# A change to a kernel

A Trainium2 kernel in Tile for eight cores. Each change is traced through the code before it is run; then its result is given, and at the end why.

## The inputs

From the reference program:

~~~python
D_MODEL = 1024
BATCH = 1
SEQ = 1024
DEPTH = 2
ATTN_WIDTH = D_MODEL // 2
CONV_CHANNELS = D_MODEL - ATTN_WIDTH
V_HEAD_DIM = 64
N_HEADS = ATTN_WIDTH // V_HEAD_DIM
QK_NOPE_DIM = 64
QK_ROPE_DIM = 32
QK_HEAD_DIM = QK_NOPE_DIM + QK_ROPE_DIM
Q_LORA_RANK = 384
KV_LORA_RANK = 256
CONV_GROUPS = 8
CONV_KERNEL = 3
D_FF = 4 * D_MODEL
PLE_DIM = 256
ROPE_THETA = 10000.0
Q_BLOCK = 128
EPS = 1e-6
IN_SPLITS = (Q_LORA_RANK, KV_LORA_RANK, QK_ROPE_DIM, CONV_CHANNELS, CONV_CHANNELS, CONV_CHANNELS)
IN_WIDTH = sum(IN_SPLITS)
kernel_name = "hybrid_mla_shortconv_sandwich_encoder"
_drawn_inputs = setup_float32
def setup_float32(seed: int = 0) -> dict:
    key = jax.random.key(0)
    ks = jax.random.split(key, 24)
    f32 = jnp.float32
    def w(k, shape, fan_in):
        return jax.random.normal(k, shape, f32) * (fan_in ** -0.5)
    def gain(k, dim):
        return 1.0 + 0.02 * jax.random.normal(k, (DEPTH, dim), f32)
    return {
        "x": jax.random.normal(ks[0], (BATCH, SEQ, D_MODEL), f32),
        "p": jax.random.normal(ks[1], (DEPTH, BATCH, SEQ, PLE_DIM), f32),
        "g_pre_mix": gain(ks[2], D_MODEL),
        "w_in": w(ks[3], (DEPTH, D_MODEL, IN_WIDTH), D_MODEL),
        "g_q_a": gain(ks[4], Q_LORA_RANK),
        "w_q_b": w(ks[5], (DEPTH, Q_LORA_RANK, N_HEADS * QK_HEAD_DIM), Q_LORA_RANK),
        "g_kv_a": gain(ks[6], KV_LORA_RANK),
        "w_kv_b": w(ks[7], (DEPTH, KV_LORA_RANK, N_HEADS * (QK_NOPE_DIM + V_HEAD_DIM)), KV_LORA_RANK),
        "w_conv": w(ks[8], (DEPTH, CONV_KERNEL, CONV_CHANNELS), CONV_KERNEL),
        "g_attn_out": gain(ks[9], ATTN_WIDTH),
        "g_conv_out": gain(ks[10], CONV_CHANNELS),
        "w_out": w(ks[11], (DEPTH, ATTN_WIDTH + CONV_CHANNELS, D_MODEL), ATTN_WIDTH + CONV_CHANNELS),
        "g_post_mix": gain(ks[12], D_MODEL),
        "g_pre_mlp": gain(ks[13], D_MODEL),
        "w_mlp_up": w(ks[14], (DEPTH, D_MODEL, D_FF), D_MODEL),
        "w_mlp_down": w(ks[15], (DEPTH, D_FF, D_MODEL), D_FF),
        "g_post_mlp": gain(ks[16], D_MODEL),
        "g_pre_ple": gain(ks[17], D_MODEL),
        "w_ple_gate": w(ks[18], (DEPTH, D_MODEL, D_MODEL), D_MODEL),
        "w_ple_proj": w(ks[19], (DEPTH, PLE_DIM, D_MODEL), PLE_DIM),
        "g_post_ple": gain(ks[20], D_MODEL),
    }
def setup_float32(seed=0):
    import zlib
    import numpy as np
    out = dict(_drawn_inputs(seed))
    spreads = {}
    factors = {'g_q_a': 5.512,
     'g_kv_a': 3.125,
     'g_attn_out': 4.783,
     'g_conv_out': 5.129,
     'g_post_mix': 3.526,
     'g_pre_mlp': 3.687,
     'g_post_mlp': 4.165,
     'g_pre_ple': 8.0,
     'g_post_ple': 4.534}
    for name, (base, spread) in spreads.items():
        noise = np.random.default_rng([zlib.crc32(name.encode()), seed]).standard_normal(out[name].shape)
        drawn = base * np.exp(spread * noise) if base else spread * noise
        out[name] = __import__('jax').numpy.asarray(drawn.astype(out[name].dtype))
    for name, factor in factors.items():
        out[name] = (out[name] * factor).astype(out[name].dtype)
    return out
def setup_inputs():
    return {k: jnp.asarray(v).astype(jnp.bfloat16) for k, v in setup_float32(0).items()}
~~~

## The kernel

This version passes the check below.

~~~python
import numpy as np
import concourse.bass as bass
from concourse import mybir
from concourse.libnrt import PhysicalAddress
from concourse.replica_groups import get_dma_mask_from_physical, logical_to_physical_core_id
D, T, NC = 1024, 128, 8
FF = 4096
DEPTH = 2
EPS = 1e-6
BF = mybir.dt.bfloat16
HF = mybir.dt.float16
F32 = mybir.dt.float32
AF = mybir.ActivationFunctionType
ALU = mybir.AluOpType
AX = mybir.AxisListType
GROUPS = [list(range(8))]
NODE = 128
def peers(arm):
    base = arm.logical - arm.logical % 8
    node = arm.node_id_4 & 1
    me = logical_to_physical_core_id(arm.logical, node, trn_type="TRN2")
    out = []
    for r in range(8):
        ph = logical_to_physical_core_id(base + r, node, trn_type="TRN2")
        out.append((PhysicalAddress.from_phys(ph), get_dma_mask_from_physical(me, ph)))
    return arm.logical % 8, out
def input_shard_spec():
    m = ("core_a", "core_b", "hbm")
    return {"x": (None, m, None), "p": (None, None, m, None)}
def rope_matrix():
    half = 16
    inv = 1.0 / (10000.0 ** (np.arange(0, 32, 2, dtype=np.float32) / np.float32(32)))
    ang = np.arange(1024, dtype=np.float32)[:, None] * inv[None, :].astype(np.float32)
    cos, sin = np.cos(ang).T.astype(np.float32), np.sin(ang).T.astype(np.float32)
    m = np.ones((128, 1024), np.float32)
    m[64:80], m[80:96] = cos, cos
    m[96:112], m[112:128] = -sin, sin
    return np.ascontiguousarray(m.reshape(128, 8, 128).transpose(1, 0, 2)).reshape(1024, 128)
def kernel(tc, ins, outs):
    nc = tc.nc
    out = outs[0]
    V, S, G, PE = nc.vector, nc.scalar, nc.gpsimd, nc.tensor
    pid = nc.partition_id()
    rope_d = nc.inline_tensor(rope_matrix(), name="rope_tab")
    bd = np.zeros((128, 128), np.float16)
    bd[:64, :64] = 1.0
    bd[64:, 64:] = 1.0
    cst_d = nc.inline_tensor(np.concatenate([np.eye(128, dtype=np.float16), bd], 1), name="cst_tab")
    import contextlib
    es = contextlib.ExitStack()
    with es:
        cp = es.enter_context(tc.sbuf_pool(name="const", bufs=1))
        ap_ = es.enter_context(tc.sbuf_pool(name="act", bufs=1))
        wp = es.enter_context(tc.sbuf_pool(name="wts", bufs=1))
        pp = es.enter_context(tc.psum_pool(name="ps", bufs=1))
        turn = {"n": 0, "acc": 0}
        def b1(dt=F32, n=512):
            b = 2 + turn["n"] % 6
            turn["n"] += 1
            return pp.tile([128, n], dt, name="b1", tag="s%d" % b, bufs=1, offset=b * 2048)
        def b2(dt=F32, n=1024):
            turn["n"] += turn["n"] % 2
            b = 2 + turn["n"] % 6
            turn["n"] += 2
            return pp.tile([128, n], dt, name="b2", tag="d%d" % b, bufs=1, offset=b * 2048)
        def acc():
            b = turn["acc"] % 2
            turn["acc"] += 1
            return pp.tile([128, 512], F32, name="acc", tag="a%d" % b, bufs=1, offset=b * 2048)
        def tile(nm, shape, dt=F32, bufs=1, tag=None):
            return ap_.tile(list(shape), dt, name=nm, tag=tag or nm, bufs=bufs)
        S.preload_act_table_set("natural_log_exp_and_others")
        xin = tile("xin", [128, D], BF)
        nc.sync.dma_start(out=xin[:], in_=ins["x"][0])
        cst = cp.tile([128, 256], HF, name="cst")
        nc.scalar.dma_start(out=cst[:], in_=cst_d[:, :])
        identh, bdh = cst[:, 0:128], cst[:, 128:256]
        g1r = cp.tile([66, 128], BF, name="g1r")
        g2r = cp.tile([80, 128], BF, name="g2r")
        def rows(v):
            return v.flatten().rearrange("(c p) -> c p", p=128)
        offs1, offs2 = {}, {}
        o = 0
        for nm in ["g_pre_mix", "g_q_a", "g_kv_a", "w_conv", "g_attn_out", "g_conv_out"]:
            r = rows(ins[nm][:, :] if nm != "w_conv" else ins[nm][:, :, :])
            n = r.shape[0]
            nc.scalar.dma_start(out=g1r[o:o + n, :], in_=r)
            offs1[nm] = (o, n // 2)
            o += n
        rope = cp.tile([128, T], F32, name="rope")
        G.dma_start(out=rope[:], in_=rope_d[bass.ds(pid * 128, 128), :])
        pin = cp.tile([128, 2, 256], BF, name="pin")
        G.dma_start(out=pin[:], in_=ins["p"][:, 0].rearrange("l t c -> t l c"))
        o = 0
        for nm in ["g_post_mix", "g_pre_mlp", "g_post_mlp", "g_pre_ple", "g_post_ple"]:
            r = rows(ins[nm][:, :])
            n = r.shape[0]
            G.dma_start(out=g2r[o:o + n, :], in_=r)
            offs2[nm] = (o, n // 2)
            o += n
        ident = cp.tile([128, 128], BF, name="ident")
        V.tensor_copy(ident[:], identh)
        ones = cp.tile([128, 128], BF, name="ones")
        V.memset(ones[:], 1.0)
        epsc = cp.tile([128, 2], F32, name="epsc")
        V.memset(epsc[:, 0:1], EPS)
        V.memset(epsc[:, 1:2], 1.0)
        wkr = cp.tile([128, 2, 8, 128], BF, name="wkr")
        V.memset(wkr[:], 0.0)
        nmpad = cp.tile([128, 8, 128], HF, name="nmpad")
        V.memset(nmpad[:], 0.0)
        halr = cp.tile([128, 10, 8], HF, name="halr")
        V.memset(halr[:], 0.0)
        qkr = cp.tile([128, 8, 2, T], HF, name="qkr")
        V.memset(qkr[96:128], 0.0)
        V.memset(qkr[96:97, :, 1, :], 1.0)
        vr = cp.tile([128, 8, 72], HF, name="vr")
        V.memset(vr[:, :, 64:65], 1.0)
        loads = []
        def wload(dst, src):
            i = nc.sync.dma_start(out=dst, in_=src)
            if len(loads) >= 3:
                tc.add_manual_dep(
                    i.ins, loads[-3].ins.name,
                    mybir.DependencyInfo(mybir.DependencyClass.Sync, mybir.DependencyReason.DATA),
                    reason="bound the loads in flight")
            loads.append(i)
        NW = 10
        def wtile():
            return wp.tile([128, 4096], BF, name="w", tag="w", bufs=NW)
        def kcols(w, c0, n):
            return w[:, c0:c0 + n].rearrange("(k p) c -> p k c", p=128)
        def load_layer(l):
            w = {}
            w["lat"] = wp.tile([128, 8, 672], BF, name="wlat", tag="wlat", bufs=1)
            lsrc = kcols(ins["w_in"][l], 0, 672)
            for k in range(0, 8, 4):
                wload(w["lat"][:, k:k + 4], lsrc[:, k:k + 4])
            w["qraw"] = wp.tile([128, 3, 768], BF, name="wqraw", tag="wqraw", bufs=1)
            wload(w["qraw"][:], kcols(ins["w_q_b"][l], 0, 768))
            w["kv"] = wp.tile([128, 2, 1024], BF, name="wkv", tag="wkv", bufs=1)
            wload(w["kv"][:], kcols(ins["w_kv_b"][l], 0, 1024))
            def cols8(src, c0):
                t = wtile()
                v = t[:].rearrange("p (k c) -> p k c", k=8)
                sv = kcols(src, c0, 512)
                for k in range(0, 8, 4):
                    wload(v[:, k:k + 4], sv[:, k:k + 4])
                return v
            def rows4(src, r0):
                t = wtile()
                v = t[:].rearrange("p (k c) -> p k c", k=4)
                sv = src[r0:r0 + 512, :].rearrange("(k p) c -> p k c", p=128)
                for k in range(0, 4, 2):
                    wload(v[:, k:k + 2], sv[:, k:k + 2])
                return v
            w["gc"] = cols8(ins["w_in"][l], 672 + 512)
            w["ci"] = cols8(ins["w_in"][l], 672 + 1024)
            w["gb"] = cols8(ins["w_in"][l], 672)
            w["proj"] = wp.tile([128, 2, 1024], BF, name="wproj", tag="wproj", bufs=1)
            wload(w["proj"][:], kcols(ins["w_ple_proj"][l], 0, 1024))
            for half in (1, 0):
                w["out", half] = rows4(ins["w_out"][l], half * 512)
            for j in range(8):
                w["up", j] = cols8(ins["w_mlp_up"][l], j * 512)
                w["down", j] = rows4(ins["w_mlp_down"][l], j * 512)
            for j in range(2):
                w["gate", j] = cols8(ins["w_ple_gate"][l], j * 512)
            return w
        def to_cols(src, n, nm):
            ps = b1(BF, 1024)
            PE.transpose(ps[:, 0:n], src[0:n, :], ident[0:n, 0:n])
            dst = cp.tile([128, n], F32, name=nm)
            V.tensor_copy(dst[:], ps[:, 0:n])
            return dst
        xT = cp.tile([128, 8, T], F32, name="xT")
        ps = b1(BF, 1024)
        for c in range(8):
            PE.transpose(ps[:, c * 128:(c + 1) * 128], xin[:, c * 128:(c + 1) * 128], ident[:])
        psv = ps[:].rearrange("p (c t) -> p c t", c=8)
        H = [slice(0, 64), slice(64, 128)]
        V.tensor_copy(xT[:, :, H[0]], psv[:, :, H[0]])
        S.copy(xT[:, :, H[1]], psv[:, :, H[1]])
        gcols1 = to_cols(g1r, 66, "gcols1")
        gcols2 = None
        gprod = {}
        def gcolr(nm, l, c=0, n_=8):
            if nm in gprod:
                return gprod[nm][:, l, c:c + n_]
            t_, (o, n) = (gcols1, offs1[nm]) if nm in offs1 else (gcols2, offs2[nm])
            return t_[:, o + l * n + c:o + l * n + c + n_]
        def rb(r, n):
            return r.unsqueeze(1).broadcast_to([r.shape[0], n, r.shape[1]])
        def cb(g, t):
            return g.unsqueeze(2).broadcast_to([g.shape[0], g.shape[1], t])
        def ones_sum(ps, col, sq, c0, n, t):
            for c in range(n):
                PE.matmul(ps[:, col:col + t], ones[:], sq[:, c0 + c, :], start=(c == 0), stop=(c == n - 1))
        def rstd(dst, src, n, k=-0.5, eps=0):
            sz = src.shape[1]
            ln = tile("ln%d" % sz, [128, sz], bufs=1 if sz > 128 else 2)
            S.activation(ln[:], src, AF.Ln, scale=1.0 / n, bias=epsc[:, eps:eps + 1])
            S.activation(dst, ln[:], AF.Exp, scale=k)
        def sumsq(src, nm):
            sq = tile(nm, [128, 8, 64], BF, bufs=2)
            S.activation(sq[:], src, AF.Square)
            ms = b1()
            ones_sum(ms, 0, sq, 0, 8, 64)
            return ms
        def cols(ps, wv, rhs, n, t):
            nk = rhs.shape[1]
            for c in range(n):
                for k in range(nk):
                    PE.matmul(ps[:, c * t:(c + 1) * t], wv[:, k, c * 128:(c + 1) * 128],
                              rhs[:, k, :], start=(k == 0), stop=(k == nk - 1))
        def accum(ps, wv, rhs, nk, first, last):
            if last:
                order = [(k, c) for c in range(8) for k in range(nk)]
            else:
                order = [(k, c) for k in range(nk) for c in range(8)]
            for i, (k, c) in enumerate(order):
                PE.matmul(ps[:, c * 64:(c + 1) * 64], wv[:, k, c * 128:(c + 1) * 128], rhs[:, k, :],
                          start=(first and i == 0), stop=(last and k == nk - 1), skip_group_check=True)
        def v8(ps):
            return ps[:].rearrange("p (c t) -> p c t", c=8)
        def swap(dst, src):
            with tc.collective(replica_groups=GROUPS, shared_outs=[dst], sems=2) as cc:
                passed = cc.remote_sem_update_broadcast(cc.sems[1]).ins
                for arm in tc.SwitchCoreId([mybir.EngineType.Pool], n=2 * NODE):
                    rank, to = peers(arm)
                    pa, mask = to[rank ^ 1]
                    cc.remote_dma_fused([bass.RemoteDMATransfer(
                        dma_engine_mask=mask, srcs=[src],
                        dsts=[bass.Dst(dst, rid=pa.rid, pnc=pa.pnc, write_sem=cc.sems[0].sem)],
                        alu_op=bass.HOSTGEN_ALU_COPY)])
                    n = bin(mask).count("1")
                cc.wait_inc(cc.sems[0], n, acquire=[dst])
                cc.wait_inc(cc.sems[1], passed.remote_sem_inc(), acquire=[dst])
        def premix(l, h):
            ms = sumsq(xT[:, :, H[h]], "sqx")
            xg0 = tile("xgn", [128, 8, 64], F32, bufs=1)
            V.tensor_tensor(xg0[:], xT[:, :, H[h]], cb(gcolr("g_pre_mix", l), 64), op=ALU.mult)
            R0 = tile("R0", [128, 64], bufs=2)
            rstd(R0[:], ms[:, 0:64], D)
            V.tensor_tensor(xh[:, :, H[h]], xg0[:], rb(R0[:], 8), op=ALU.mult)
        def residual(ps, h, l, gpost, gnext, xg):
            yv = v8(ps)
            sq = tile("sqy", [128, 8, 64], BF, bufs=2)
            for a in (0, 4):
                S.activation(sq[:, a:a + 4, :], yv[:, a:a + 4, :], AF.Square)
            ms = b1()
            ones_sum(ms, 0, sq, 0, 8, 64)
            ygn = tile("ygn", [128, 8, 64], bufs=1)
            V.tensor_tensor(ygn[:], yv, cb(gcolr(gpost + gnext, l), 64), op=ALU.mult)
            xgn = tile("xgn", [128, 8, 64], bufs=1)
            G.tensor_tensor(xgn[:], xT[:, :, H[h]], cb(gcolr(gnext, l), 64), op=ALU.mult)
            yg = tile("yg", [128, 8, 64], bufs=2)
            V.tensor_tensor(yg[:], yv, cb(gcolr(gpost, l), 64), op=ALU.mult)
            r = tile("Ry", [128, 64], bufs=2)
            rstd(r[:], ms[:, 0:64], D)
            for a in (0, 4):
                V.tensor_tensor(ygn[:, a:a + 4], ygn[:, a:a + 4], rb(r[:], 4), op=ALU.mult)
                V.tensor_tensor(xg[:, a:a + 4], xgn[:, a:a + 4], ygn[:, a:a + 4], op=ALU.add)
            G.tensor_tensor(yg[:], yg[:], rb(r[:], 8), op=ALU.mult)
            G.tensor_tensor(xT[:, :, H[h]], xT[:, :, H[h]], yg[:], op=ALU.add)
        w = load_layer(0)
        xh = tile("xh", [128, 8, T], HF)
        for h in range(2):
            premix(0, h)
        for l in range(DEPTH):
            wq = wp.tile([128, 3, 8, 128], BF, name="wq", tag="wq", bufs=1)
            G.tensor_copy(wkr[:, l, :, 64:96], w["lat"][:, :, 640:672])
            G.tensor_copy(wkr[:, l, :, 96:112], w["lat"][:, :, 656:672])
            G.tensor_copy(wkr[:, l, :, 112:128], w["lat"][:, :, 640:656])
            qv = w["qraw"][:].rearrange("p k (h d) -> p k h d", h=8)
            for k in range(3):
                G.tensor_copy(wq[:, k, :, 0:96], qv[:, k, :, :])
                G.tensor_copy(wq[:, k, :, 96:112], qv[:, k, :, 80:96])
                G.tensor_copy(wq[:, k, :, 112:128], qv[:, k, :, 64:80])
            qks = tile("qks", [128, 8, 2, T], HF)
            ckv = tile("ckv", [128, 2, T], HF)
            zl, zg, Mq = {}, {}, {}
            for h in range(2):
                zl[h] = b1()
                for c in range(5):
                    for k in range(8):
                        PE.matmul(zl[h][:, c * 64:(c + 1) * 64], w["lat"][:, k, c * 128:(c + 1) * 128],
                                  xh[:, k, H[h]], start=(k == 0), stop=(k == 7))
                for k in range(8):
                    PE.matmul(zl[h][:, 320:384], wkr[:, l, k, :], xh[:, k, H[h]], start=(k == 0), stop=(k == 7))
            for h in range(2):
                zv = zl[h][:, 0:384].rearrange("p (c t) -> p c t", c=6)
                sqz = tile("sqz", [128, 5, 64], BF, bufs=2)
                S.activation(sqz[:], zv[:, 0:5, :], AF.Square)
                zg[h] = tile("zg", [128, 5, 64], HF, bufs=2)
                V.tensor_tensor(zg[h][:, 0:3, :], zv[:, 0:3, :], cb(gcolr("g_q_a", l, 0, 3), 64), op=ALU.mult)
                V.tensor_tensor(zg[h][:, 3:5, :], zv[:, 3:5, :], cb(gcolr("g_kv_a", l, 0, 2), 64), op=ALU.mult)
                ms2 = b1()
                ones_sum(ms2, 64, sqz, 3, 2, 64)
                ones_sum(ms2, 0, sqz, 0, 3, 64)
                skv = tile("skv", [128, 64], bufs=2)
                rstd(skv[:], ms2[:, 64:128], 256)
                V.tensor_tensor(ckv[:, :, H[h]], zg[h][:, 3:5, :], rb(skv[:], 2), op=ALU.mult)
                Mq[h] = tile("Mq", [128, 64], bufs=2)
                rstd(Mq[h][:], ms2[:, 0:64], 384)
                V.tensor_tensor(Mq[h][:], Mq[h][:], rope[:, H[h]], op=ALU.mult)
                kre = tile("kre", [128, 64], bufs=2)
                V.tensor_tensor(kre[64:128, :], zv[64:128, 5, :], rope[64:128, H[h]], op=ALU.mult)
                V.tensor_tensor(kre[64:96, :], kre[64:96, :], kre[96:128, :], op=ALU.add)
                S.copy(qks[64:96, :, 1, H[h]], kre[64:96, :].unsqueeze(1).broadcast_to([32, 8, 64]))
            for h in range(2):
                qps = b1()
                for hd in range(8):
                    for k in range(3):
                        PE.matmul(qps[:, hd * 64:(hd + 1) * 64], wq[:, k, hd, :], zg[h][:, k, :],
                                  start=(k == 0), stop=(k == 2))
                kps = b1()
                for hd in range(8):
                    for k in range(2):
                        PE.matmul(kps[:, hd * 64:(hd + 1) * 64], w["kv"][:, k, hd * 128:(hd + 1) * 128],
                                  ckv[:, k, H[h]], start=(k == 0), stop=(k == 1))
                qpv = v8(qps)
                qr = tile("qr", [128, 8, 64], HF, bufs=2)
                V.tensor_tensor(qr[64:128], qpv[64:128], rb(Mq[h][64:128, :], 8), op=ALU.mult)
                V.tensor_tensor(qks[0:64, :, 0, H[h]], qpv[0:64], rb(Mq[h][0:64, :], 8), op=ALU.mult)
                V.tensor_tensor(qks[64:96, :, 0, H[h]], qr[64:96], qr[96:128], op=ALU.add)
                S.copy(qks[0:64, :, 1, H[h]], kps[0:64, :].rearrange("p (h t) -> p h t", h=8))
            vps = b1()
            for k in range(2):
                PE.matmul(vps[:], ckv[:, k, :],
                          w["kv"][:, k, :].rearrange("p (h d) -> p h d", h=8)[:, :, 64:128],
                          start=(k == 0), stop=(k == 1))
            vs = tile("vs", [128, 8, 64], HF)
            S.copy(vs[:], vps[:].rearrange("p (h d) -> p h d", h=8))
            with tc.collective(replica_groups=GROUPS, shared_outs=[qkr[0:96], vr[:, :, 0:64]], sems=1) as cc:
                (rs,) = cc.sems
                n1 = cc.remote_dma_broadcast_einops(
                    qkr[0:96].rearrange("p r a t -> p r (a t)"), qks[0:96].rearrange("p r a t -> p r (a t)"),
                    remote_sem=rs, rearrange="R p S f -> S p R f")
                n2 = cc.remote_dma_broadcast_einops(vr[:, :, 0:64], vs[:], remote_sem=rs,
                                                    rearrange="R p S f -> S p R f")
                cc.wait_inc(rs, n1 + n2, acquire=[qkr[0:96], vr[:, :, 0:64]])
            gps = b1()
            cols(gps, w["gc"], xh, 4, T)
            gcs = tile("c2", [128, 4, T])
            S.copy(gcs[:], gps[:].rearrange("p (c t) -> p c t", c=4))
            cps = b1()
            cols(cps, w["ci"], xh, 4, T)
            ue = tile("ue", [128, 4, T + 2])
            V.tensor_tensor(ue[:, :, 1:T + 1], cps[:].rearrange("p (c t) -> p c t", c=4), gcs[:], op=ALU.mult)
            hals = tile("hals", [128, 2, 4], HF)
            G.tensor_copy(hals[:, 0, :], ue[:, :, 1])
            G.tensor_copy(hals[:, 1, :], ue[:, :, T])
            with tc.collective(replica_groups=GROUPS, shared_outs=[halr[:, 1:9, :]], sems=1) as cc:
                (rs,) = cc.sems
                n1 = cc.remote_dma_broadcast_einops(halr[:, 1:9, :], hals[:].rearrange("p a c -> p (a c)"),
                                                    remote_sem=rs, repeat="R p f -> S p R f")
                cc.wait_inc(rs, n1, acquire=[halr[:, 1:9, :]])
            if l == 0:
                gcols2 = to_cols(g2r, 80, "gcols2")
                for a, b in (("g_post_mix", "g_pre_mlp"), ("g_post_mlp", "g_pre_ple")):
                    t = cp.tile([128, 2, 8], F32, name=a + b)
                    for i in range(2):
                        V.tensor_tensor(t[:, i, :], gcolr(a, i), gcolr(b, i), op=ALU.mult)
                    gprod[a + b] = t
            pT = tile("pT", [128, 8, 1024], HF, tag="big16")
            os_ = tile("os_", [128, 8, 64], HF)
            def nat(b):
                np_ = b2()
                for hh in range(2):
                    PE.matmul(np_[:, hh * 512:(hh + 1) * 512], qkr[0:96, b, 0, :], qkr[0:96, 4 * hh:4 * hh + 4, 1, :],
                              start=True, stop=True)
                V.tensor_reduce(nmpad[:, b, 96:97], np_[:], axis=AX.X, op=ALU.max, negate=True)
            def negmax(hh):
                tp = b1(HF, 1024)
                for b in range(4):
                    PE.transpose(tp[:, b * 128:(b + 1) * 128], nmpad[:, 4 * hh + b, :], identh)
                S.copy(qkr[96:97, 4 * hh:4 * hh + 4, 0, :], tp[96:97, 0:512].rearrange("p (b t) -> p b t", b=4))
            def probs(hh, kb):
                sp = b2()
                for i in range(2):
                    PE.matmul(sp[:, i * 512:(i + 1) * 512], qkr[:, kb + i, 1, :],
                              qkr[:, 4 * hh:4 * hh + 4, 0, :], start=True, stop=True)
                S.activation(pT[:, kb:kb + 2, hh * 512:(hh + 1) * 512],
                             sp[:].rearrange("p (a q) -> p a q", a=2), AF.Exp, scale=96.0 ** -0.5)
            def values(hh):
                op_ = b1()
                ov = op_[:].rearrange("p (b d) -> p b d", b=4)
                for b in range(4):
                    q = 4 * hh + b
                    for kb in range(8):
                        PE.matmul(ov[:, b, 0:65], pT[:, kb, q * 128:(q + 1) * 128], vr[:, kb, 0:65],
                                  start=(kb == 0), stop=(kb == 7))
                osq = tile("osq", [128, 4, 64])
                S.activation(osq[:], ov[:, :, 0:64], AF.Square)
                l2 = tile("l2", [128, 4, 1])
                S.activation(l2[:], ov[:, :, 64:65], AF.Square, scale=EPS ** 0.5)
                ss = tile("ss", [128, 4, 1])
                V.tensor_reduce(ss[:], osq[:], axis=AX.X, op=ALU.add)
                V.scalar_tensor_tensor(ss[:], ss[:], 1.0 / 64, l2[:], op0=ALU.mult, op1=ALU.add)
                lg = tile("lg", [128, 4, 1])
                S.activation(lg[:], ss[:], AF.Ln)
                rg = tile("rg", [128, 4, 1])
                S.activation(rg[:], lg[:], AF.Exp, scale=-0.5)
                V.tensor_tensor(os_[:, 4 * hh:4 * hh + 4, :], ov[:, :, 0:64], rg[:].broadcast_to([128, 4, 64]), op=ALU.mult)
            bps = b1()
            gbs = tile("gbs", [128, 4, T])
            pt2 = None
            with tc.manual_schedule(engines={mybir.EngineType.PE}):
                for b in range(4):
                    nat(b)
                negmax(0)
                for i in range(4):
                    nat(4 + i)
                    probs(0, 2 * i)
                negmax(1)
                for c in range(4):
                    for k in range(8):
                        PE.matmul(bps[:, c * T:(c + 1) * T], w["gb"][:, k, c * 128:(c + 1) * 128],
                                  xh[:, k, :], start=(k == 0), stop=(k == 7))
                S.copy(gbs[:], bps[:].rearrange("p (c t) -> p c t", c=4))
                probs(1, 0)
                probs(1, 2)
                values(0)
                probs(1, 4)
                probs(1, 6)
                values(1)
            orv = tile("orv", [128, 8, 64], HF)
            with tc.collective(replica_groups=GROUPS, shared_outs=[orv[:]], sems=1) as cc:
                (rs,) = cc.sems
                n1 = cc.remote_dma_broadcast_einops(orv[:], os_[:], remote_sem=rs, rearrange="R p S f -> S p R f")
                cc.wait_inc(rs, n1, acquire=[orv[:]])
            G.tensor_copy(ue[:, :, 0:1], halr[:, bass.ds(pid, 1), 4:8].rearrange("p a c -> p c a"))
            G.tensor_copy(ue[:, :, T + 1:T + 2], halr[:, bass.ds(pid + 2, 1), 0:4].rearrange("p a c -> p c a"))
            cv = tile("cv", [128, 4, T])
            c2 = tile("c2", [128, 4, T])
            G.tensor_tensor(cv[:], ue[:, :, 1:T + 1], cb(gcolr("w_conv", l, 4, 4), T), op=ALU.mult)
            G.tensor_tensor(c2[:], ue[:, :, 0:T], cb(gcolr("w_conv", l, 0, 4), T), op=ALU.mult)
            G.tensor_tensor(cv[:], cv[:], c2[:], op=ALU.add)
            c3 = tile("c2", [128, 4, T])
            G.tensor_tensor(c3[:], ue[:, :, 2:T + 2], cb(gcolr("w_conv", l, 8, 4), T), op=ALU.mult)
            G.tensor_tensor(cv[:], cv[:], c3[:], op=ALU.add)
            G.tensor_tensor(cv[:], cv[:], gbs[:], op=ALU.mult)
            csq = tile("csq", [128, 4, T], HF)
            G.tensor_tensor(csq[:], cv[:], cv[:], op=ALU.mult)
            cms = b1()
            PE.matmul(cms[:], bdh, csq[:].rearrange("p c t -> p (c t)"), start=True, stop=True)
            rc = tile("ygn", [128, 512])
            rstd(rc[:], cms[:], 64)
            G.tensor_tensor(cv[:], cv[:], cb(gcolr("g_conv_out", l, 0, 4), T), op=ALU.mult)
            mixc = tile("mixc", [128, 4, T], HF)
            V.tensor_tensor(mixc[:], cv[:], rc[:].rearrange("p (c t) -> p c t", c=4), op=ALU.mult)
            ptp = b1(BF, 1024)
            for k in range(2):
                PE.transpose(ptp[:, k * 128:(k + 1) * 128], pin[:, l, k * 128:(k + 1) * 128], ident[:])
            pt = tile("pt", [128, 2, T], BF)
            V.tensor_copy(pt[:], ptp[:, 0:256].rearrange("p (k t) -> p k t", k=2))
            e = tile("e", [128, 8, T])
            for a in range(2):
                eps_ = b1()
                cols(eps_, w["proj"][:, :, a * 512:(a + 1) * 512], pt, 4, T)
                S.copy(e[:, 4 * a:4 * a + 4, :], eps_[:].rearrange("p (c t) -> p c t", c=4))
            yp = [acc(), acc()]
            for h in range(2):
                accum(yp[h], w["out", 1], mixc[:, :, H[h]], 4, True, False)
            tp = b1(HF, 1024)
            for j in range(4):
                PE.transpose(tp[:, j * 128:(j + 1) * 128], orv[:, 2 * j:2 * j + 2, :].rearrange("p a d -> p (a d)"), identh)
            mixa = tile("mixa", [128, 4, T], HF)
            V.tensor_tensor(mixa[:], tp[:, 0:512].rearrange("p (c t) -> p c t", c=4),
                            cb(gcolr("g_attn_out", l, 0, 4), T), op=ALU.mult)
            xg = {}
            for h in range(2):
                accum(yp[h], w["out", 0], mixa[:, :, H[h]], 4, False, True)
                xg[h] = tile("xg", [128, 8, 64], BF, bufs=3)
                residual(yp[h], h, l, "g_post_mix", "g_pre_mlp", xg[h])
                pg = tile("pg", [128, 8, 64], BF, bufs=2)
                swap(pg[:], xg[h][:])
            R2, fp, uts = {}, {}, {}
            def up(j, h):
                if j == 0:
                    ms = sumsq(xT[:, :, H[h]], "sqx")
                    R2[h] = tile("R2", [128, 64], bufs=2)
                    rstd(R2[h][:], ms[:, 0:64], D)
                    fp[h] = acc()
                ups = b1()
                cols(ups, w["up", j], xg[h], 4, 64)
                r = tile("r", [128, 4, 64], F32, bufs=2)
                V.tensor_tensor(r[:], ups[:, 0:256].rearrange("p (c t) -> p c t", c=4), rb(R2[h][:], 4), op=ALU.mult)
                u = tile("u", [128, 4, 64], BF, bufs=4)
                rf, uf = r[:].rearrange("p c t -> p (c t)"), u[:].rearrange("p c t -> p (c t)")
                V.scalar_tensor_tensor(uf, rf, 0.0, rf, op0=ALU.max, op1=ALU.mult)
                uts[j, h] = u
            def down(j, h):
                accum(fp[h], w["down", j], uts[j, h], 4, j == 0, j == 7)
            xp = {}
            def after(h):
                xp[h] = tile("xg", [128, 8, 64], BF, bufs=3)
                residual(fp[h], h, l, "g_post_mlp", "g_pre_ple", xp[h])
            SK = 3
            for j in range(8 + SK + 1):
                for h, jj in ((0, j), (1, j - SK)):
                    if 0 <= jj < 8:
                        up(jj, h)
                    if 0 <= jj - 1 < 8:
                        down(jj - 1, h)
                        if jj - 1 == 7:
                            after(h)
            wn = load_layer(l + 1) if l + 1 < DEPTH else None
            for h in range(2):
                gp = b1()
                for j in range(2):
                    cols(gp[:, j * 256:(j + 1) * 256], w["gate", j], xp[h], 4, 64)
                ms = sumsq(xT[:, :, H[h]], "sqx")
                R4 = tile("R4", [128, 64], bufs=2)
                rstd(R4[:], ms[:, 0:64], D)
                v = tile("yg", [128, 8, 64], bufs=2)
                vf = v[:].rearrange("p c t -> p (c t)")
                V.tensor_tensor(v[:], v8(gp), rb(R4[:], 8), op=ALU.mult)
                V.tensor_scalar_max(vf, vf, -87.0)
                S.activation(vf, vf, AF.Exp, scale=-1.0)
                S.activation(vf, vf, AF.Ln, bias=epsc[:, 1:2])
                S.activation(vf, vf, AF.Exp, scale=-1.0)
                V.tensor_tensor(v[:], v[:], e[:, :, H[h]], op=ALU.mult)
                ms = sumsq(v[:], "sqy")
                V.tensor_tensor(v[:], v[:], cb(gcolr("g_post_ple", l), 64), op=ALU.mult)
                R5 = tile("Ry", [128, 64], bufs=2)
                rstd(R5[:], ms[:, 0:64], D)
                V.tensor_tensor(v[:], v[:], rb(R5[:], 8), op=ALU.mult)
                V.tensor_tensor(xT[:, :, H[h]], xT[:, :, H[h]], v[:], op=ALU.add)
                if l + 1 < DEPTH:
                    premix(l + 1, h)
            w = wn
        ev = tile("ev", [128, 8, D], BF, tag="big16")
        fin = tile("fin", [128, D], BF)
        for h in range(2):
            xb = tile("xb", [128, 8, 64], BF, bufs=2)
            V.tensor_copy(xb[:], xT[:, :, H[h]])
            ps = b1(BF, 1024)
            for c in range(8):
                PE.transpose(ps[0:64, c * 128:(c + 1) * 128], xb[:, c, :], ident[:])
            V.tensor_copy(fin[H[h], 0:512], ps[0:64, 0:512])
            S.copy(fin[H[h], 512:1024], ps[0:64, 512:1024])
            with tc.collective(replica_groups=GROUPS, shared_outs=[ev[H[h]]], sems=1) as cc:
                (rs,) = cc.sems
                n1 = cc.remote_dma_broadcast_einops(ev[H[h]], fin[H[h]], remote_sem=rs, repeat="R p f -> S p R f")
                cc.wait_inc(rs, n1, acquire=[ev[H[h]]])
            nc.sync.dma_start(out=out[0].rearrange("(r h p) f -> h p r f", r=8, h=2)[h], in_=ev[H[h]])
~~~

## The check

Each version is built for the chip and then run in the instruction-level simulator with its race detector on. The run must end, and the outputs must be finite and agree with the reference within bounds. A version can fail by a data race, a semaphore race, a deadlock, NaN or inf, wrong values, a read of memory that it has not written, or a refusal by the build. The simulator fills memory that was never written with NaN and refuses most reads of bytes that still belong to an earlier tile. Tile gives a tile its slot at its first write; tiles of one tag take their slots in the order in which the code first writes them, while other ready work may be reordered; a deadlock over slots is found when the kernel is built. The race detector takes semaphore waits and drains, with what follows from them, as order. Queue order serves between TensorE's matmuls and transposes, except in the row-tile case below; on another engine it does not order a compute instruction's write after an earlier compute instruction's read, whatever the distance. It also counts as data races, when nothing orders them, two engines on one PSUM bank and 32-partition quadrant, reads included; two matmuls from different row tiles of one tiling mode into one bank and quadrant; and two Pool instructions in which different Q7 cores both read or both write the same 16 partitions, the cores being counted from each operand's start partition. A wait on an engine's compute instruction covers its earlier compute instructions. Most reads of SBUF or PSUM bytes last written under another tensor's name are refused, padding included.

## Change 1, to the kernel above

~~~diff
--- before.py
+++ after.py
@@ -24,9 +24,14 @@
         ph = logical_to_physical_core_id(base + r, node, trn_type="TRN2")
         out.append((PhysicalAddress.from_phys(ph), get_dma_mask_from_physical(me, ph)))
     return arm.logical % 8, out
+def first_engines(mask, n):
+    on = [e for e in range(16) if mask >> e & 1][:n]
+    assert len(on) == n
+    return sum(1 << e for e in on)
 def input_shard_spec():
     m = ("core_a", "core_b", "hbm")
-    return {"x": (None, m, None), "p": (None, None, m, None)}
+    return {"x": (None, m, None), "p": (None, None, m, None),
+            "w_mlp_up": (None, None, "hbm"), "w_mlp_down": (None, "hbm", None)}
 def rope_matrix():
     half = 16
     inv = 1.0 / (10000.0 ** (np.arange(0, 32, 2, dtype=np.float32) / np.float32(32)))
@@ -53,9 +58,10 @@
         ap_ = es.enter_context(tc.sbuf_pool(name="act", bufs=1))
         wp = es.enter_context(tc.sbuf_pool(name="wts", bufs=1))
         pp = es.enter_context(tc.psum_pool(name="ps", bufs=1))
-        turn = {"n": 0, "acc": 0}
+        turn = {"n": 0, "up": 0, "banks": (2, 8)}
         def b1(dt=F32, n=512):
-            b = 2 + turn["n"] % 6
+            lo, hi = turn["banks"]
+            b = lo + turn["n"] % (hi - lo)
             turn["n"] += 1
             return pp.tile([128, n], dt, name="b1", tag="s%d" % b, bufs=1, offset=b * 2048)
         def b2(dt=F32, n=1024):
@@ -63,10 +69,12 @@
             b = 2 + turn["n"] % 6
             turn["n"] += 2
             return pp.tile([128, n], dt, name="b2", tag="d%d" % b, bufs=1, offset=b * 2048)
-        def acc():
-            b = turn["acc"] % 2
-            turn["acc"] += 1
-            return pp.tile([128, 512], F32, name="acc", tag="a%d" % b, bufs=1, offset=b * 2048)
+        def acc(b, n=512):
+            return pp.tile([128, n], F32, name="acc", tag="a%d_%d" % (b, n), bufs=1, offset=b * 2048)
+        def bup():
+            b = 4 + turn["up"] % 2
+            turn["up"] += 1
+            return pp.tile([128, 512], F32, name="bup", tag="s%d" % b, bufs=1, offset=b * 2048)
         def tile(nm, shape, dt=F32, bufs=1, tag=None):
             return ap_.tile(list(shape), dt, name=nm, tag=tag or nm, bufs=bufs)
         S.preload_act_table_set("natural_log_exp_and_others")
@@ -102,9 +110,10 @@
         V.tensor_copy(ident[:], identh)
         ones = cp.tile([128, 128], BF, name="ones")
         V.memset(ones[:], 1.0)
-        epsc = cp.tile([128, 2], F32, name="epsc")
+        epsc = cp.tile([128, 3], F32, name="epsc")
         V.memset(epsc[:, 0:1], EPS)
         V.memset(epsc[:, 1:2], 1.0)
+        V.memset(epsc[:, 2:3], EPS ** 1.5)
         wkr = cp.tile([128, 2, 8, 128], BF, name="wkr")
         V.memset(wkr[:], 0.0)
         nmpad = cp.tile([128, 8, 128], HF, name="nmpad")
@@ -161,7 +170,7 @@
             wload(w["proj"][:], kcols(ins["w_ple_proj"][l], 0, 1024))
             for half in (1, 0):
                 w["out", half] = rows4(ins["w_out"][l], half * 512)
-            for j in range(8):
+            for j in range(4):
                 w["up", j] = cols8(ins["w_mlp_up"][l], j * 512)
                 w["down", j] = rows4(ins["w_mlp_down"][l], j * 512)
             for j in range(2):
@@ -198,9 +207,8 @@
                 PE.matmul(ps[:, col:col + t], ones[:], sq[:, c0 + c, :], start=(c == 0), stop=(c == n - 1))
         def rstd(dst, src, n, k=-0.5, eps=0):
             sz = src.shape[1]
-            ln = tile("ln%d" % sz, [128, sz], bufs=1 if sz > 128 else 2)
-            S.activation(ln[:], src, AF.Ln, scale=1.0 / n, bias=epsc[:, eps:eps + 1])
-            S.activation(dst, ln[:], AF.Exp, scale=k)
+            S.activation(dst, src, AF.Ln, scale=1.0 / n, bias=epsc[:, eps:eps + 1])
+            S.activation(dst, dst, AF.Exp, scale=k)
         def sumsq(src, nm):
             sq = tile(nm, [128, 8, 64], BF, bufs=2)
             S.activation(sq[:], src, AF.Square)
@@ -223,19 +231,16 @@
                           start=(first and i == 0), stop=(last and k == nk - 1), skip_group_check=True)
         def v8(ps):
             return ps[:].rearrange("p (c t) -> p c t", c=8)
-        def swap(dst, src):
-            with tc.collective(replica_groups=GROUPS, shared_outs=[dst], sems=2) as cc:
-                passed = cc.remote_sem_update_broadcast(cc.sems[1]).ins
-                for arm in tc.SwitchCoreId([mybir.EngineType.Pool], n=2 * NODE):
-                    rank, to = peers(arm)
-                    pa, mask = to[rank ^ 1]
-                    cc.remote_dma_fused([bass.RemoteDMATransfer(
-                        dma_engine_mask=mask, srcs=[src],
-                        dsts=[bass.Dst(dst, rid=pa.rid, pnc=pa.pnc, write_sem=cc.sems[0].sem)],
-                        alu_op=bass.HOSTGEN_ALU_COPY)])
-                    n = bin(mask).count("1")
-                cc.wait_inc(cc.sems[0], n, acquire=[dst])
-                cc.wait_inc(cc.sems[1], passed.remote_sem_inc(), acquire=[dst])
+        def send(cc, slot, dst, src):
+            for arm in tc.SwitchCoreId([mybir.EngineType.Pool], n=2 * NODE):
+                rank, to = peers(arm)
+                pa, mask = to[rank ^ 1]
+                mask = first_engines(mask, 16)
+                cc.remote_dma_fused([bass.RemoteDMATransfer(
+                    dma_engine_mask=mask, srcs=[src],
+                    dsts=[bass.Dst(dst, rid=pa.rid, pnc=pa.pnc, write_sem=cc.sems[slot].sem)],
+                    alu_op=bass.HOSTGEN_ALU_COPY)])
+            cc.wait_inc(cc.sems[slot], 16, acquire=[dst], expected_ns=2500)
         def premix(l, h):
             ms = sumsq(xT[:, :, H[h]], "sqx")
             xg0 = tile("xgn", [128, 8, 64], F32, bufs=1)
@@ -243,8 +248,7 @@
             R0 = tile("R0", [128, 64], bufs=2)
             rstd(R0[:], ms[:, 0:64], D)
             V.tensor_tensor(xh[:, :, H[h]], xg0[:], rb(R0[:], 8), op=ALU.mult)
-        def residual(ps, h, l, gpost, gnext, xg):
-            yv = v8(ps)
+        def residual(yv, h, l, gpost, gnext, xg, e2=None):
             sq = tile("sqy", [128, 8, 64], BF, bufs=2)
             for a in (0, 4):
                 S.activation(sq[:, a:a + 4, :], yv[:, a:a + 4, :], AF.Square)
@@ -257,12 +261,18 @@
             yg = tile("yg", [128, 8, 64], bufs=2)
             V.tensor_tensor(yg[:], yv, cb(gcolr(gpost, l), 64), op=ALU.mult)
             r = tile("Ry", [128, 64], bufs=2)
-            rstd(r[:], ms[:, 0:64], D)
+            if e2 is None:
+                rstd(r[:], ms[:, 0:64], D)
+            else:
+                m = tile("my", [128, 64], bufs=2)
+                V.scalar_tensor_tensor(m[:], ms[:, 0:64], 1.0 / D, e2[:], op0=ALU.mult, op1=ALU.add)
+                S.activation(m[:], m[:], AF.Ln)
+                S.activation(r[:], m[:], AF.Exp, scale=-0.5)
             for a in (0, 4):
                 V.tensor_tensor(ygn[:, a:a + 4], ygn[:, a:a + 4], rb(r[:], 4), op=ALU.mult)
                 V.tensor_tensor(xg[:, a:a + 4], xgn[:, a:a + 4], ygn[:, a:a + 4], op=ALU.add)
-            G.tensor_tensor(yg[:], yg[:], rb(r[:], 8), op=ALU.mult)
-            G.tensor_tensor(xT[:, :, H[h]], xT[:, :, H[h]], yg[:], op=ALU.add)
+            V.tensor_tensor(yg[:], yg[:], rb(r[:], 8), op=ALU.mult)
+            V.tensor_tensor(xT[:, :, H[h]], xT[:, :, H[h]], yg[:], op=ALU.add)
         w = load_layer(0)
         xh = tile("xh", [128, 8, T], HF)
         for h in range(2):
@@ -455,59 +465,79 @@
                 PE.transpose(ptp[:, k * 128:(k + 1) * 128], pin[:, l, k * 128:(k + 1) * 128], ident[:])
             pt = tile("pt", [128, 2, T], BF)
             V.tensor_copy(pt[:], ptp[:, 0:256].rearrange("p (k t) -> p k t", k=2))
-            e = tile("e", [128, 8, T])
+            e = tile("e", [128, 8, T], BF)
             for a in range(2):
                 eps_ = b1()
                 cols(eps_, w["proj"][:, :, a * 512:(a + 1) * 512], pt, 4, T)
                 S.copy(e[:, 4 * a:4 * a + 4, :], eps_[:].rearrange("p (c t) -> p c t", c=4))
-            yp = [acc(), acc()]
-            for h in range(2):
-                accum(yp[h], w["out", 1], mixc[:, :, H[h]], 4, True, False)
-            tp = b1(HF, 1024)
-            for j in range(4):
-                PE.transpose(tp[:, j * 128:(j + 1) * 128], orv[:, 2 * j:2 * j + 2, :].rearrange("p a d -> p (a d)"), identh)
-            mixa = tile("mixa", [128, 4, T], HF)
-            V.tensor_tensor(mixa[:], tp[:, 0:512].rearrange("p (c t) -> p c t", c=4),
-                            cb(gcolr("g_attn_out", l, 0, 4), T), op=ALU.mult)
-            xg = {}
-            for h in range(2):
-                accum(yp[h], w["out", 0], mixa[:, :, H[h]], 4, False, True)
-                xg[h] = tile("xg", [128, 8, 64], BF, bufs=3)
-                residual(yp[h], h, l, "g_post_mix", "g_pre_mlp", xg[h])
-                pg = tile("pg", [128, 8, 64], BF, bufs=2)
-                swap(pg[:], xg[h][:])
-            R2, fp, uts = {}, {}, {}
-            def up(j, h):
-                if j == 0:
-                    ms = sumsq(xT[:, :, H[h]], "sqx")
-                    R2[h] = tile("R2", [128, 64], bufs=2)
-                    rstd(R2[h][:], ms[:, 0:64], D)
-                    fp[h] = acc()
-                ups = b1()
-                cols(ups, w["up", j], xg[h], 4, 64)
-                r = tile("r", [128, 4, 64], F32, bufs=2)
-                V.tensor_tensor(r[:], ups[:, 0:256].rearrange("p (c t) -> p c t", c=4), rb(R2[h][:], 4), op=ALU.mult)
-                u = tile("u", [128, 4, 64], BF, bufs=4)
-                rf, uf = r[:].rearrange("p c t -> p (c t)"), u[:].rearrange("p c t -> p (c t)")
-                V.scalar_tensor_tensor(uf, rf, 0.0, rf, op0=ALU.max, op1=ALU.mult)
-                uts[j, h] = u
-            def down(j, h):
-                accum(fp[h], w["down", j], uts[j, h], 4, j == 0, j == 7)
-            xp = {}
-            def after(h):
-                xp[h] = tile("xg", [128, 8, 64], BF, bufs=3)
-                residual(fp[h], h, l, "g_post_mlp", "g_pre_ple", xp[h])
-            SK = 3
-            for j in range(8 + SK + 1):
-                for h, jj in ((0, j), (1, j - SK)):
-                    if 0 <= jj < 8:
-                        up(jj, h)
-                    if 0 <= jj - 1 < 8:
-                        down(jj - 1, h)
-                        if jj - 1 == 7:
-                            after(h)
+            turn["banks"] = (6, 8)
+            X2 = [tile("X2_%d" % h, [128, 2, 8, 64], BF, tag=("gbs", "cv")[h]) for h in range(2)]
+            fs = [tile("fs%d" % h, [128, 8, 64], BF) for h in range(2)]
+            fr = [tile("fr%d" % h, [128, 8, 64], BF) for h in range(2)]
+            xp, e2 = {}, {}
+            with tc.collective(replica_groups=GROUPS, sems=4, alternate_barrier_sems=True, stream="pair",
+                               shared_outs=[X2[0][:, 1], X2[1][:, 1], fr[0][:], fr[1][:]]) as cc:
+                yp = [acc(0), acc(1)]
+                for h in range(2):
+                    accum(yp[h], w["out", 1], mixc[:, :, H[h]], 4, True, False)
+                tp = b1(HF, 1024)
+                for j in range(4):
+                    PE.transpose(tp[:, j * 128:(j + 1) * 128], orv[:, 2 * j:2 * j + 2, :].rearrange("p a d -> p (a d)"), identh)
+                mixa = tile("mixa", [128, 4, T], HF)
+                V.tensor_tensor(mixa[:], tp[:, 0:512].rearrange("p (c t) -> p c t", c=4),
+                                cb(gcolr("g_attn_out", l, 0, 4), T), op=ALU.mult)
+                for h in range(2):
+                    accum(yp[h], w["out", 0], mixa[:, :, H[h]], 4, False, True)
+                    residual(v8(yp[h]), h, l, "g_post_mix", "g_pre_mlp", X2[h][:, 0])
+                    send(cc, h, X2[h][:, 1], X2[h][:, 0])
+                fp, uts = {}, {}
+                def up(j, h):
+                    if j == 0:
+                        fp[h] = acc(2 - 2 * h, 1024)
+                        ms = sumsq(xT[:, :, H[h]], "sqx")
+                        e2[h] = tile("e2", [128, 64], bufs=2)
+                        S.activation(e2[h][:], ms[:, 0:64], AF.Square, scale=EPS ** 0.5 / D, bias=epsc[:, 2:3])
+                    ups = bup()
+                    for c in range(4):
+                        for k in range(8):
+                            PE.matmul(ups[:, c * 128:(c + 1) * 128], w["up", j][:, k, c * 128:(c + 1) * 128],
+                                      X2[h][:, :, k, :], start=(k == 0), stop=(k == 7))
+                    r = tile("r", [128, 512], F32, bufs=2)
+                    S.activation(r[:], ups[:], AF.Relu)
+                    u = tile("u", [128, 4, 128], BF, bufs=3)
+                    V.scalar_tensor_tensor(u[:].rearrange("p c t -> p (c t)"), ups[:], 0.0, r[:], op0=ALU.max, op1=ALU.mult)
+                    uts[j, h] = u
+                def down(j, h):
+                    order = [(c, k) for c in range(8) for k in range(4)]
+                    for c, k in order:
+                        PE.matmul(fp[h][:, c * 128:(c + 1) * 128], w["down", j][:, k, c * 128:(c + 1) * 128],
+                                  uts[j, h][:, k, :], start=(j == 0 and c % 4 == 0 and k == 0), stop=(j == 3 and k == 3),
+                                  skip_group_check=True)
+                def give(h):
+                    fv = fp[h][:].rearrange("p (c s t) -> p c s t", c=8, s=2)
+                    S.copy(fs[h][:, 0:4], fv[:, 0:4, 1])
+                    S.copy(fs[h][:, 4:8], fv[:, 4:8, 1])
+                    send(cc, 2 + h, fr[h][:], fs[h][:])
+                def after(h):
+                    fv = fp[h][:].rearrange("p (c s t) -> p c s t", c=8, s=2)
+                    y = tile("ysum", [128, 8, 64], tag="ue")
+                    V.tensor_tensor(y[:], fv[:, :, 0], fr[h][:], op=ALU.add)
+                    xp[h] = tile("xg", [128, 8, 64], BF, bufs=2)
+                    residual(y[:], h, l, "g_post_mlp", "g_pre_ple", xp[h], e2[h])
+                for h in range(2):
+                    up(0, h)
+                    for j in range(4):
+                        if j < 3:
+                            up(j + 1, h)
+                        down(j, h)
+                        if h == 1 and j == 0:
+                            after(0)
+                    give(h)
+            after(1)
             wn = load_layer(l + 1) if l + 1 < DEPTH else None
             for h in range(2):
+                if h == 1:
+                    turn["banks"] = (2, 8)
                 gp = b1()
                 for j in range(2):
                     cols(gp[:, j * 256:(j + 1) * 256], w["gate", j], xp[h], 4, 64)
@@ -532,7 +562,7 @@
                     premix(l + 1, h)
             w = wn
         ev = tile("ev", [128, 8, D], BF, tag="big16")
-        fin = tile("fin", [128, D], BF)
+        fin = tile("fin", [128, D], BF, tag="xin")
         for h in range(2):
             xb = tile("xb", [128, 8, 64], BF, bufs=2)
             V.tensor_copy(xb[:], xT[:, :, H[h]])
@@ -541,8 +571,15 @@
                 PE.transpose(ps[0:64, c * 128:(c + 1) * 128], xb[:, c, :], ident[:])
             V.tensor_copy(fin[H[h], 0:512], ps[0:64, 0:512])
             S.copy(fin[H[h], 512:1024], ps[0:64, 512:1024])
-            with tc.collective(replica_groups=GROUPS, shared_outs=[ev[H[h]]], sems=1) as cc:
-                (rs,) = cc.sems
-                n1 = cc.remote_dma_broadcast_einops(ev[H[h]], fin[H[h]], remote_sem=rs, repeat="R p f -> S p R f")
-                cc.wait_inc(rs, n1, acquire=[ev[H[h]]])
+            with tc.collective(replica_groups=GROUPS, shared_outs=[ev[H[h]]], sems=1,
+                               alternate_barrier_sems=True, stream="pair") as cc:
+                for arm in tc.SwitchCoreId([mybir.EngineType.Pool], n=2 * NODE):
+                    rank, to = peers(arm)
+                    pa, mask = to[0]
+                    cc.remote_dma_fused([bass.RemoteDMATransfer(
+                        dma_engine_mask=first_engines(mask, 8), srcs=[fin[H[h]]],
+                        dsts=[bass.Dst(ev[H[h], rank], rid=pa.rid, pnc=pa.pnc, write_sem=cc.sems[0].sem)],
+                        alu_op=bass.HOSTGEN_ALU_COPY)])
+                    if rank == 0:
+                        cc.wait_inc(cc.sems[0], 64, acquire=[ev[H[h]]], expected_ns=2500)
             nc.sync.dma_start(out=out[0].rearrange("(r h p) f -> h p r f", r=8, h=2)[h], in_=ev[H[h]])
~~~

### Trace

1. The diff in order.
   - `first_engines` keeps the lowest n bits of a DMA mask and asserts that there are n.
   - `input_shard_spec` shards `w_mlp_up` on its last dim and `w_mlp_down` on its middle dim over `"hbm"`.
   - `turn["banks"]` gives `b1` a range. `acc(b, n)` takes an explicit bank, and `bup` alternates banks 4 and 5 under tags `s4`, `s5`.
   - `epsc` gains column 2. `load_layer` loads four up/down pairs. `rstd` works in place.
   - `swap` becomes `send`, without the `passed` semaphore.
   - `residual` takes a view and an optional `e2`, and its last two operations move from Pool to Vector.
   - `e` becomes bf16. The MLP runs inside one collective with four semaphores. New tiles are `X2` (tags `gbs`, `cv`), `fs`, `fr`, `ysum` (tag `ue`), `my` and `e2`.
   - `fin` takes tag `xin`. The final broadcast into `ev` becomes a send to rank 0, with a wait only there.

2. Sharding and indices. `"hbm"` is the last axis of x's shard tuple, so it flips with `rank ^ 1`. Each core holds 4096/2 = 2048 columns. `cols8(..., j * 512)` with j = 0..3 reads 0..511 up to 1536..2047, and `rows4` the same rows. The pair covers all of FF.

3. Up and down. `X2[h][:, :, k, :]` is [128, 2, 64], 128 moving columns. Four c blocks fill 512 fp32, one bank. `fp[h]` is [128, 1024] fp32, two banks. With j = 0, c = 0 and k = 0, `start` clears the first bank; c = 1..3 find clear bits in their columns and overwrite; c = 4 clears the second bank. For j = 1..3 nothing clears, so sums add. That matches the first_mm rule in the Trainium skill's PSUM page. Is anything else writing those banks meanwhile? `fp[0]` holds 2–3, `fp[1]` 0–1, `bup` 4–5 and `b1` 6–7. They are disjoint.

4. Does `fp[1]` collide with `yp`? `yp` sits in banks 0 and 1, and its last reader is the `yg` product in `residual`, traced before the first `down(0, 1)`. The two tiles have disjoint lifetimes at fixed offsets, and nothing before `yp`'s release needs `fp[1]`. No cycle appears. At gate h = 1 the range returns to (2, 8); `fp[0]` was last read by `after(0)` and `give(0)`, which need nothing later.

5. The arithmetic without R2. Before, u = R2² relu(ups)². Now u = relu(ups)². The norm needs eps·R2⁻⁴ = eps(ms/D + EPS)² in place of eps. `AF.Square, scale=EPS ** 0.5 / D, bias=epsc[:, 2:3]` with EPS^1.5 gives (sqrt(EPS)·ms/D + EPS^1.5)², the same value. `V.scalar_tensor_tensor(m[:], ms, 1.0 / D, e2)` adds it before Ln. Values agree apart from bf16 rounding of `fs` and `e`.

6. Operands. The Vector operation on `ups` and `r` has one PSUM tensor, and so does `y` from `fv[:, :, 0]` and `fr`. In `residual` Pool keeps only `xgn`, all in SBUF. Relu is filler in every activation table set by the skill's ScalarE page. All legal.

7. Tags and space. `X2` is 2·8·64·2 = 2048 bytes, equal to `gbs` and `cv` (4·128·4). `gbs` is last read by a Pool multiply and `cv` by the `mixc` product, both traced before the collective. `ysum` (2048) fits `ue` (2080), after the convolution's reads. New bytes: `fs` and `fr` 4096, `my` 512, `e2` 512, `u` +1024, `r` +2048, in all 8192. Freed: `e` 2048, `fin` 2048, `ln` 2560, `pg` 2048, `xg` 1024, `R2` 512, in all 10240. Space shrinks.

8. Weight slots. A layer uses 5 + 8 + 2 = 15 tiles in ten slots. Layer 1's `gc` takes the slot of the sixth tile, `up0`, already consumed. The eleventh tile of layer 1 takes the slot of its own `gc`, used before the MLP. No circular wait.

9. Source reuse after removing `passed`. Can `fs[0]` or `X2[0][:, 0]` be rewritten while the partner's DMA still reads it? In layer 1 `gbs` comes after `nat`, which needs the whole `qkr` broadcast. The partner sends its part only after a chain from `fr` and X2's waits through `xT` and `premix`. The reuse is behind that data. The sends use separate slots 0..3, each awaited with 16, equal to a 16-engine mask. Whether the pair's mask has 16 bits is not visible.

10. Barriers. `alternate_barrier_sems` stands where `passed` stood. Uses on stream `pair` run A, B, A, B: layer 0, layer 1, final h = 0, final h = 1. To reuse B a core must pass A of final 0, hence every core has announced that collective. No overlap shows; the internals of the barrier are unseen.

11. Pool order. `send(cc, 0, ...)` waits for the partner's half 0, whose send precedes the partner's own wait. The same holds for slots 1, 2 and 3. No mutual wait.

12. The final gather on rank 0. Each of eight ranks issues `dsts=[bass.Dst(ev[H[h], rank], ...)]` to `to[0]` on 8 engines, 64 increments. `wait_inc(cc.sems[0], 64, ...)` runs on rank 0 and matches. Rank 0's `ev[H[h]]`, [64, 8, 1024], is then fully written.

13. The final gather on ranks 1–7. All transfers go to `pa, mask = to[0]`, so who writes `ev` there? Formerly `repeat="R p f -> S p R f"` wrote every core's `ev`. Now no printed instruction writes it on ranks 1..7, and the wait is skipped by `if rank == 0`. Yet the unchanged line `nc.sync.dma_start(out=..., in_=ev[H[h]])` lies outside the switch and runs on every core.

14. What bytes does that store read? `ev` has tag `big16`, bufs 1, 8·1024·2 = 16384 bytes, exactly `pT`'s slot. On ranks 1..7 the last writes there are layer 1's `S.activation(pT[:, kb:kb + 2, ...])`, made under the name `pT`. The read under `ev` is therefore of bytes last written under another tensor's name, which the check refuses. Might `shared_outs=[ev[H[h]]]` count as a write? It names the destination but moves no data to those cores; any marking by the builder is unseen. Even if allowed, those cores' outputs would hold old probabilities, harmless only where core 0's output alone is compared.

15. Weighing. The pair-split MLP closes on banks, sums and slots. The 16-bit mask, the barrier and `wait_inc` inside a switch arm rest on unseen code. The one definite fault in printed lines is the output store on ranks 1..7, reading `ev` over `pT`'s bytes on every schedule at the first final half. The forecast is a refused read; the main doubt is how the collective marks its shared output.

Verdict before the run: it reads memory that it has not written, or goes out of bounds (chance of passing: 38 in 100).

### Result

The version read memory that it had not written, or went out of bounds.

~~~text
concourse.bass_interp.WorkerFailure: Worker process crashed during simulation: 2 (exit code 1), 3 (exit code 1), 5 (exit code 1)
Worker 2 raised RuntimeError: Attempt to read data for sbuf tensor ev_5726 (id: 284) accessed memory that's potentially conflicting with
- pT_3383 (line 79, id: 199)
(The other workers' errors are in this exception's `raised`, and on stderr.)
~~~

## Trying a fix

Steps 13 and 14 found this fault. Worker 2 is one of the ranks that never receive `ev`, and its unconditional store reads `ev_5726` (id 284) over bytes of `pT_3383` (id 199). Every storing core must receive all eight pieces; restoring the broadcast supplies them and keeps every core's output.

~~~diff
--- before.py
+++ after.py
@@ -572,14 +572,7 @@
             V.tensor_copy(fin[H[h], 0:512], ps[0:64, 0:512])
             S.copy(fin[H[h], 512:1024], ps[0:64, 512:1024])
-            with tc.collective(replica_groups=GROUPS, shared_outs=[ev[H[h]]], sems=1,
-                               alternate_barrier_sems=True, stream="pair") as cc:
-                for arm in tc.SwitchCoreId([mybir.EngineType.Pool], n=2 * NODE):
-                    rank, to = peers(arm)
-                    pa, mask = to[0]
-                    cc.remote_dma_fused([bass.RemoteDMATransfer(
-                        dma_engine_mask=first_engines(mask, 8), srcs=[fin[H[h]]],
-                        dsts=[bass.Dst(ev[H[h], rank], rid=pa.rid, pnc=pa.pnc, write_sem=cc.sems[0].sem)],
-                        alu_op=bass.HOSTGEN_ALU_COPY)])
-                    if rank == 0:
-                        cc.wait_inc(cc.sems[0], 64, acquire=[ev[H[h]]], expected_ns=2500)
+            with tc.collective(replica_groups=GROUPS, shared_outs=[ev[H[h]]], sems=1) as cc:
+                (rs,) = cc.sems
+                n1 = cc.remote_dma_broadcast_einops(ev[H[h]], fin[H[h]], remote_sem=rs, repeat="R p f -> S p R f")
+                cc.wait_inc(rs, n1, acquire=[ev[H[h]]])
             nc.sync.dma_start(out=out[0].rearrange("(r h p) f -> h p r f", r=8, h=2)[h], in_=ev[H[h]])
~~~

Each core now receives all eight rows of both halves of `ev`, and its store waits for that count, so no byte of `pT` is read. The tile sizes do not change. The broadcast is the form that passed before the change. The open risk is a race that the crash hid: the two MLP collectives on stream `pair` run without `passed`, and their source reuse and barriers rest partly on unprinted code. Chance of passing: 70 in 100.

The patched version passed the check.

The run confirms that with the broadcast back every core's store passes the check; the patched version was not run on a chip. The patch cures the fault and keeps the split MLP. It gives up the gather to rank 0, with the final collectives' stream and alternating barrier. "Every storing core must receive all eight pieces" is too strong: the refused read asks only for bytes written under `ev`, and the printed check does not say which cores' outputs are compared.

## Why change 1 failed

The deciding rule, that most reads of SBUF or PSUM bytes last written under another tensor's name are refused, comes from the check's text. Before the change `repeat="R p f -> S p R f"` pushed into every core's `ev`, and each store waited for that data. On a chip the narrowed version's store would move stale `pT` bytes on ranks 1 to 7 without fault, so their outputs would be wrong.

The trace in hindsight. Steps 13 and 14 decided it. The message settles step 14's doubt about `shared_outs`: the listing does not count as a write.

Step 11 is false: "`send(cc, 0, ...)` waits for the partner's half 0". Here `cc.wait_inc` itself executes nothing; later accesses of the acquired buffer wait. Step 12's "`wait_inc(cc.sems[0], 64, ...)` runs on rank 0" has the same error: the count holds rank 0's later store. Its total, 8·8 = 64, is right. Step 13's "the wait is skipped by `if rank == 0`" is loose in the same way: the store after the join depends on the largest count over the arms on every rank, and on ranks 1 to 7 the join itself pads the count, so the store proceeds there without any data.

Step 9's "the partner's DMA still reads it" is false as well: `send` is a push with `srcs=[src]`, so a core's own transfer reads its source and writes the partner's buffer. Step 9's 16-engine mask and step 10's barrier rested on unseen code. The patched version keeps the mask, and keeps the alternating barrier in the two MLP collectives, and passes, so neither fails the simulator there. Step 10's two final uses of stream `pair` and step 12's 8-engine masks are gone from it, so its pass does not test them.

To carry over. When a broadcast is narrowed to fewer receivers, check every read of the destination that still runs on a core that no longer receives, and who last wrote those bytes there, under which tile name.
